# A change to a kernel

A Trainium2 kernel in Tile. Each change is traced through the code before it is run; then its result is given, and at the end why.

## The inputs

From the reference program:

~~~python
D_MODEL = 1024
BATCH = 1
SEQ = 512
DEPTH = 4
N_MIXERS = 3
EPS = 1e-6
N_POOL_LAYERS = (DEPTH + 2) // 3
N_GDN_LAYERS = (DEPTH + 1) // 3
N_MLA_LAYERS = DEPTH // 3
POOL_WIDTH = 2 * D_MODEL
POOL_WINDOWS = (2, 4, 8, 16)
POOL_GROUP = POOL_WIDTH // len(POOL_WINDOWS)
GDN_HEADS = 8
GDN_DK = 128
GDN_DV = 256
GDN_CONV = 4
GDN_CHUNK = 64
GDN_QK = GDN_HEADS * GDN_DK
GDN_V = GDN_HEADS * GDN_DV
GDN_CONV_CH = 2 * GDN_QK + GDN_V
GDN_IN = 2 * GDN_QK + 2 * GDN_V + 2 * GDN_HEADS
MLA_HEADS = 16
MLA_NOPE = 128
MLA_ROPE = 64
MLA_V = 128
MLA_Q_LORA = 768
MLA_KV_LORA = 512
MLA_QK = MLA_NOPE + MLA_ROPE
MLA_WIDTH = MLA_HEADS * MLA_V
MLA_IN = MLA_Q_LORA + MLA_KV_LORA + MLA_ROPE + MLA_WIDTH
ROPE_THETA = 10000.0
Q_BLOCK = 128
DEPTH_2 = 2
CHUNK = 64
QBLOCK = 128
MAX_STREAM_OFFSET = 4096
D_SSD = D_MODEL
SSD_HEADDIM = 64
SSD_HEADS = D_SSD // SSD_HEADDIM
SSD_GROUPS = 4
D_STATE = 128
SSD_CONV = 4
SSD_CHUNK = CHUNK
D_CONV = D_MODEL
CONF_KERNEL = 31
DIFF_HEADS = 8
def setup_inputs(seed=0):
    out = dict(first_inputs(seed))
    for name, value in second_inputs(seed + 1).items():
        if name != "x":
            out[name + "_2"] = value
    return out
def setup_inputs(seed=0):
    import zlib
    import numpy as np
    out = dict(_drawn_inputs(seed))
    spreads = {}
    factors = {'pool_scale': 3.197,
     'gdn_norm_g': 4.18,
     'mla_q_norm_g': 8.0,
     'mla_kv_norm_g': 8.0,
     'a_conv_b_2': 2.768,
     'a_d_skip_2': 2.899,
     'a_dw_b_2': 5.383,
     'a_ln_w_2': 4.267,
     'a_ln_b_2': 8.0,
     'c_q_norm_w_2': 5.064,
     'c_k_norm_w_2': 4.475,
     'c_lq1_2': 4.045,
     'c_lk1_2': 7.879,
     'c_lk2_2': 8.0,
     'c_subln_w_2': 3.91}
    for name, (base, spread) in spreads.items():
        noise = np.random.default_rng([zlib.crc32(name.encode()), seed]).standard_normal(out[name].shape)
        drawn = base * np.exp(spread * noise) if base else spread * noise
        out[name] = __import__('jax').numpy.asarray(drawn.astype(out[name].dtype))
    for name, factor in factors.items():
        out[name] = (out[name] * factor).astype(out[name].dtype)
    return out
~~~

## The kernel

This version passes the check below. Parts that the changes do not touch are left out, as marked.

~~~python
import itertools
import math
from contextlib import ExitStack
import numpy as np
import concourse.bass as bass
import concourse.tile as tile
from concourse import mybir
F32 = mybir.dt.float32
F32R = mybir.dt.float32r
I32 = mybir.dt.int32
AF = mybir.ActivationFunctionType
ALU = mybir.AluOpType
AX = mybir.AxisListType
PSUM = bass.MemoryType.PSUM
DRAM = bass.MemoryType.DRAM
P = 128
S = 512
D = 1024
NC = S // P
EPS = 1e-6
LN_EPS = 1e-5
NEG = -1e30
WINDOWS = (2, 4, 8, 16)
LAM_INIT = 0.8 - 0.6 * math.exp(-0.3)
TWO_PI = 2.0 * math.pi
# ... lines 26 to 28 left out
MAGIC = 12582912.0
def _slabs(w, c):
    k, m = w.shape
    return np.ascontiguousarray(
        w.reshape(k // P, P, m // c, c).transpose(2, 1, 0, 3)
    ).reshape(m // c, P, (k // P) * c)
def _slabs_k(w, c, kh):
    k, m = w.shape
    kt = k // P
    return np.ascontiguousarray(
        w.reshape(kt // kh, kh, P, m // c, c).transpose(3, 0, 2, 1, 4)
    ).reshape(m // c * (kt // kh), P, kh * c)
def _cols(v):
    return np.asarray(v).reshape(-1, P).T
# ... lines 43 to 72 left out
def _rope_perm():
    return np.concatenate([np.arange(0, 16), np.arange(32, 48), np.arange(16, 32), np.arange(48, 64)])
def _pack(parts):
    off, o = {}, 0
    for n, a in parts:
        off[n] = (o, a.shape[1])
        o += a.shape[1]
    return off, np.ascontiguousarray(np.concatenate([a for _, a in parts], 1))
def layout(x):
# ... lines 82 to 120 left out
    def rows(v, r0):
        z = np.zeros((P, 1), np.float32)
        z[r0 : r0 + v.size, 0] = v.reshape(-1)
        return z
    a["l4"] = np.concatenate([f["c_lq1_2"][0], f["c_lk1_2"][0], f["c_lq2_2"][0], f["c_lk2_2"][0]]).reshape(1, 256)
    parts = [
# ... lines 127 to 134 left out
        ("qn", _cols(np.tile(f["c_q_norm_w_2"][0], 2))), ("kn", _cols(np.tile(f["c_k_norm_w_2"][0], 2))),
# ... lines 136 to 142 left out
TAGS = {"h": 16, "y": 36, "t": 8, "c": 6, "sq": 2, "r": 1, "rope": 3}
BANKS = {"mm": 3, "a": 2, "b": 2, "c": 1}
def weave(units, chain, per):
    for u in units:
        u()
        for _ in range(per):
            if next(chain, 0) == 0:
                break
    for _ in chain:
        pass
def chained(*gens):
    for g in gens:
        yield from g
class Net:
    def __init__(self, ctx, tc, a, poff, coff):
        self.tc, self.nc, self.a = tc, tc.nc, a
        nc = self.nc
        self.cp = ctx.enter_context(tc.tile_pool(name="cp", bufs=1))
        self.wp = ctx.enter_context(tc.tile_pool(name="wp", bufs=3))
        self.bp = ctx.enter_context(tc.tile_pool(name="bp", bufs=1))
        self.sp = ctx.enter_context(tc.tile_pool(name="sp", bufs=2))
        self.dp = ctx.enter_context(tc.tile_pool(name="dp", bufs=1, space=DRAM))
        self.pm = ctx.enter_context(tc.tile_pool(name="pm", bufs=4, space=PSUM))
# ... lines 166 to 168 left out
        par = self.cp.tile([P, npar], F32, name="par")
        nc.scalar.dma_start(par, a["params"])
        self.x = [self.cp.tile([P, S], F32, name=f"x{i}") for i in range(8)]
        for i in range(8):
            nc.sync.dma_start(self.x[i], a["xt"][i])
        con = self.cp.tile([P, ncon], F32, name="con")
        nc.gpsimd.dma_start(con, a["consts"])
        self.par, self.poff, self.con, self.coff = par, poff, con, coff
        self.ones = self.cp.tile([P, P], F32, name="ones")
# ... lines 178 to 180 left out
    def p(self, name, i=0, n=1):
        o, _ = self.poff[name]
        return self.par[:, o + i : o + i + n]
    def c(self, name):
        o, n = self.coff[name]
        return self.con[:, o : o + n]
    def cb(self, v):
        if v not in self.bias:
            t = self.cp.tile([P, 1], F32, name=f"cb{len(self.bias)}")
            self.nc.vector.memset(t, v)
            self.bias[v] = t
        return self.bias[v]
    def big(self, tag, dt=F32, shape=None):
        self.n += 1
        return self.bp.tile(shape or [P, S], dt, tag=tag, name=f"{tag}_{self.n}", bufs=TAGS[tag])
    def small(self, shape, tag, bufs, dt=F32):
        self.n += 1
        return self.sp.tile(shape, dt, tag=tag, name=f"{tag}_{self.n}", bufs=bufs)
    def ps(self, tag="mm"):
        self.n += 1
        return self.pm.tile([P, S], F32, tag=tag, name=f"ps{tag}{self.n}", bufs=BANKS[tag])
    def split(self, src, tag="y"):
        nc = self.nc
        hi, lo = self.big(tag, F32R), self.big(tag, F32R)
        nc.scalar.copy(hi, src)
        nc.vector.tensor_tensor(lo, src, hi.bitcast(F32), op=ALU.subtract)
        return hi, lo
    def split_scaled(self, src, g, tag):
        nc = self.nc
        hi, lo = self.big(tag, F32R), self.big(tag, F32R)
        nc.scalar.mul(hi, src, g)
        nc.vector.scalar_tensor_tensor(lo, src, g, hi.bitcast(F32), op0=ALU.mult, op1=ALU.subtract)
        return hi, lo
    def load_w(self, slab, f):
        nc = self.nc
        self.n += 1
        n = self.n
        raw = self.wp.tile([P, 1024], F32, tag="raw", name=f"wr{n}", bufs=2)
        nc.sync.dma_start(raw[:, :f], slab)
        hi = self.wp.tile([P, 1024], F32R, tag="hi", name=f"wh{n}", bufs=3)
        lo = self.wp.tile([P, 1024], F32R, tag="lo", name=f"wl{n}", bufs=3)
        nc.scalar.copy(hi[:, :f], raw[:, :f])
        self.rest.tensor_tensor(lo[:, :f], raw[:, :f], hi[:, :f].bitcast(F32), op=ALU.subtract)
        return hi, lo
    def mm3(self, ps, w, x, start, stop):
        nc = self.nc
        (wh, wl), (xh, xl) = w, x
        nc.tensor.matmul(ps, wh, xh, start=start, stop=False)
        nc.tensor.matmul(ps, wh, xl, start=False, stop=False)
        nc.tensor.matmul(ps, wl, xh, start=False, stop=stop)
    def proj(self, slabs, h, kt, c=P):
        wv = [
            [w[:, : kt * c].rearrange("p (k c) -> p k c", k=kt) for w in self.load_w(s, kt * c)] for s in slabs
        ]
        nk = kt * len(slabs)
        m = min(c, P)
        out = []
        for j in range(max(c // P, 1)):
            ps = self.ps()
            for k in range(nk):
                hi, lo = wv[k // kt]
                sl = slice(j * m, j * m + m)
                self.mm3(ps[:m], (hi[:, k % kt, sl], lo[:, k % kt, sl]), h[k], k == 0, k == nk - 1)
            out.append(ps)
        return out
    def projn(self, slabs, h, kt, c, emit):
        ws = []
        for slab in slabs:
            hi, lo = self.load_w(slab, kt * c)
            ws.append([w[:, : kt * c].rearrange("p (k c) -> p k c", k=kt) for w in (hi, lo)])
        nk = kt * len(slabs)
        for tp in range(2):
            ps = self.ps()
            for t in range(2):
                tok = slice((2 * tp + t) * P, (2 * tp + t) * P + P)
                for g in range(nk):
                    hi, lo = ws[g // kt]
                    xh, xl = h[g]
                    self.mm3(
                        ps[:, t * c : t * c + c], (xh[:, tok], xl[:, tok]), (hi[:, g % kt], lo[:, g % kt]),
                        g == 0, g == nk - 1,
                    )
            for t in range(2):
                emit(2 * tp + t, ps[:, t * c : t * c + c])
    def log_exp(self):
        self.tc.keep_in_program_order(self.nc.scalar.preload_act_table_set("natural_log_exp_and_others"))
    def silus(self, items):
        info = mybir.DependencyInfo(mybir.DependencyClass.Sync, mybir.DependencyReason.DATA)
        for t, _, kw in items:
            i = self.nc.scalar.activation(t, t, AF.Silu, **kw)
            if t is not items[-1][0]:
                self.tc.add_manual_dep(i.ins, items[-1][1].ins.name, info, reason="one table load for the batch")
        self.log_exp()
    def sq_add(self, acc, ap, scale=1.0, eng=None, tag="sq"):
        nc = self.nc
        if acc is None:
            acc = [None, None]
        if acc[1] is not None:
            if acc[0] is None:
                acc[0] = acc[1]
            else:
                (eng or nc.gpsimd).tensor_tensor(acc[0], acc[0], acc[1], op=ALU.add)
        acc[1] = self.big(tag)
        nc.scalar.activation(acc[1], ap, AF.Square, scale=scale)
        return acc
    def sq_sum(self, acc, bank, fold=True, eng=None):
        nc = self.nc
        a, q = acc
        if fold and a is not None:
            (eng or nc.gpsimd).tensor_tensor(q, a, q, op=ALU.add)
            a = None
        ps = self.ps(bank)
        if a is not None:
            nc.tensor.matmul(ps, self.ones, a, start=True, stop=False)
        nc.tensor.matmul(ps, self.ones, q, start=a is None, stop=True)
        return ps
    def rsqrt(self, ps, scale, eps, mul=1.0, tag="c"):
        nc = self.nc
        r = self.big(tag)
        nc.scalar.activation(r, ps, AF.Ln, bias=self.cb(eps), scale=scale)
        if mul == 1.0:
            nc.scalar.activation(r, r, AF.Exp, scale=-0.5)
        else:
            nc.scalar.activation(r, r, AF.Exp, scale=-0.5, bias=self.cb(math.log(mul)))
        return r
    def prep(self, i, g):
        return self.split_scaled(self.x[i], g, "h")
    def begin(self, g, final=False):
        self.h, self.acc, self.acc2 = [], None, None
        for i in range(8):
            self.h.append(self.prep(i, g(i)))
            self.residual_sq(i, final)
    def residual_sq(self, i, final):
        self.acc = self.sq_add(self.acc, self.x[i])
        if final:
            self.acc2 = self.sq_add(self.acc2, self.x[i], scale=self.p("final", i), tag="t")
    def newton(self, r, v):
        nc = self.nc
        nc.vector.tensor_tensor(v, v, r, op=ALU.mult)
        nc.vector.tensor_tensor(v, v, r, op=ALU.mult)
        nc.vector.scalar_tensor_tensor(r, v, 1.5, r, op0=ALU.add, op1=ALU.mult)
    def norm_r(self):
        self.log_exp()
        return self.norm_of(self.sq_sum(self.acc, "c", fold=False), "r")
    def norm_of(self, ps, tag):
        v = self.big("c")
        self.nc.vector.tensor_scalar(v, ps, -0.5 / D, -0.5 * EPS, op0=ALU.mult, op1=ALU.add)
        r = self.rsqrt(ps, 1.0 / D, EPS, tag=tag)
        self.newton(r, v)
        return r
    def tok_sums(self, src, rhs, out):
        for c in range(NC):
            self.nc.tensor.matmul(out[:, c], src[:, c * P : c * P + P], rhs, start=True, stop=True)
    def tok_r(self, r):
        pt = self.transpose4(r, "b")
        rn = self.small([P, 4], "rn", 1)
        self.nc.vector.tensor_copy(rn, pt.rearrange("p (c d) -> p c d", c=4)[:, :, 0])
        return rn
    def tok_rsqrt(self, v, tag, bufs=1):
        nc = self.nc
        r = self.small(list(v.shape), tag, bufs)
        nc.scalar.activation(r, v, AF.Ln)
        nc.scalar.activation(r, r, AF.Exp, scale=-0.5)
        nc.vector.tensor_scalar(v, v, -0.5, None, op0=ALU.mult)
        self.newton(r, v)
        return r
    def tok_scale(self, ps, rn, n, mul, tag, bufs=1):
        nc = self.nc
        shape = list(ps.shape)
        rb = rn.unsqueeze(2).to_broadcast(shape)
        v = self.small(shape, tag + "v", bufs)
        nc.vector.tensor_tensor(v, ps, rb, op=ALU.mult)
        nc.vector.tensor_tensor(v, v, rb, op=ALU.mult)
        nc.vector.tensor_scalar(v, v, 1.0 / n, EPS, op0=ALU.mult, op1=ALU.add)
        q = self.tok_rsqrt(v, tag, bufs)
        nc.vector.scalar_tensor_tensor(q, q, mul, rb, op0=ALU.mult, op1=ALU.mult)
        return q
    def apply_norm(self, x, g, r):
        nc = self.nc
        t = self.big("c")
        nc.vector.scalar_tensor_tensor(t, x, g, r, op0=ALU.mult, op1=ALU.mult)
        return self.split(t)
    def out_units(self, slabs, y, g, early=(), final=False):
        self.h, self.acc, self.acc2 = [], None, None
        held = {}
        def run(m, ps, parts, k, last):
            for slab, kt, c0, cols in parts:
                hi, lo = [
                    w[:, : kt * cols].rearrange("p (k c) -> p k c", k=kt)[:, :, c0 : c0 + P]
                    for w in (self.load_w(slab, kt * cols) if type(slab) is not tuple else slab)
                ]
                for i in range(kt):
                    self.mm3(ps, (hi[:, i], lo[:, i]), y[k], k == 0, last and k == len(y) - 1)
                    k += 1
        def first(m, tag):
            held[m] = self.ps(tag)
            run(m, held[m], slabs(m)[:1], 0, False)
        def unit(m):
            if m in held:
                ps = held.pop(m)
                run(m, ps, slabs(m)[1:], slabs(m)[0][1], True)
            else:
                ps = self.ps()
                run(m, ps, slabs(m), 0, True)
            self.nc.vector.tensor_tensor(self.x[m], ps, self.x[m], op=ALU.add)
            if g is not None:
                self.h.append(self.prep(m, g(m)))
                self.residual_sq(m, final)
        return [lambda m=m, t=t: first(m, t) for m, t in enumerate(early)], [lambda m=m: unit(m) for m in range(8)]
    def two_slabs(self, name):
        return lambda m: [(self.a[name][2 * m + i], 8, 0, P) for i in range(2)]
    def scaled(self, ps, r, tag="t", n=P):
        t = self.big(tag)
        self.last = self.nc.vector.tensor_tensor(t[:n], ps[:n], r[:n], op=ALU.mult)
        return t
    def silu_unit(self, slab, r):
        (ps,) = self.proj([slab], self.h, 8)
        z = self.scaled(ps, r)
        self.nc.scalar.activation(z, z, AF.Silu)
        return z
# ... lines 401 to 447 left out
    def softplus(self, out, src, bias, r0, n):
        nc = self.nc
        sl = slice(r0, r0 + n)
        t, u = self.big("c"), self.big("c")
        nc.scalar.activation(t[sl], src[sl], AF.Abs, bias=bias[sl])
        nc.scalar.activation(t[sl], t[sl], AF.Exp, scale=-1.0)
        nc.scalar.activation(t[sl], t[sl], AF.Ln, bias=self.cb(1.0)[sl])
        nc.vector.tensor_scalar(u[sl], src[sl], bias[sl], 0.0, op0=ALU.add, op1=ALU.max)
        nc.vector.tensor_tensor(out, u[sl], t[sl], op=ALU.add)
    def transpose4(self, src, bank):
        ps = self.ps(bank)
        n = src.shape[0]
        for c in range(NC):
            self.nc.tensor.transpose(ps[:, c * n : (c + 1) * n], src[:, c * P : (c + 1) * P], self.c("ident")[:n, :n])
        return ps
    def cumsums(self, gn, nh):
        nc = self.nc
        ps = self.ps("b")
# ... lines 466 to 471 left out
        nc.tensor.matmul(v2, self.ones, gn, start=True, stop=True)
        last = self.small([P, 4, nh], "last", 1)
# ... lines 474 to 477 left out
        hi, lo = self.big("rope", F32R, [16, S]), self.big("rope", F32R, [16, S])
# ... lines 479 to 481 left out
    def row_bcast(self, h, nh, rows, bank):
        ps = self.ps(bank)
        sel = self.small([16, P], "selr", 2, F32R)
        self.nc.vector.tensor_copy(sel[:nh], self.c("ident")[:nh, h : h + 1].to_broadcast([nh, P]))
        self.nc.tensor.matmul(ps, sel[:nh], rows[0][:nh], start=True, stop=False)
        self.nc.tensor.matmul(ps, sel[:nh], rows[1][:nh], start=False, stop=True)
        return ps
    def decay_t(self, gb, cs, h, tag):
        nc = self.nc
        d = self.big(tag)
        for c in range(NC):
            sl = slice(c * P, c * P + P)
            nc.vector.scalar_tensor_tensor(
                d[:, sl], gb[:, sl], cs[:, c, h : h + 1], self.c("maskt"), op0=ALU.subtract, op1=ALU.add
            )
        nc.scalar.activation(d, d, AF.Exp)
        return d
    def gdn(self, gnext):
# ... lines 500 to 502 left out
        def conv_unit(ct, tag="t"):
            (ps,) = self.proj([a["gdn_in"][ct]], self.h, 8)
            return conv(ct, self.scaled(ps, r), tag)
        (ps,) = self.proj([a["gdn_ba"][0]], self.h, 8, 64)
# ... lines 507 to 516 left out
        pt = self.transpose4(ab, "b")
# ... lines 518 to 520 left out
        cs, last, rows = self.cumsums(abn[:, :, 32:40], 8)
# ... lines 522 to 527 left out
        nc.vector.tensor_tensor(kd, last, cs, op=ALU.subtract)
# ... lines 529 to 531 left out
        def k_unit(hd):
            sil[hd] = conv_unit(8 + hd, "y")
            if hd % 4 == 3:
                self.silus([sil[i] for i in range(hd - 3, hd + 1)])
                for i in range(hd - 3, hd + 1):
                    sil[i] = sil[i][0]
# ... lines 538 to 572 left out
        units = [lambda hd=hd: k_unit(hd) for hd in range(8)]
# ... lines 574 to 577 left out
        def head_units(hd):
            st = heads[hd] = {}
            items = []
            def conv_in(ct):
                items.append(conv_unit(ct))
            def gate(i):
                (ps,) = self.proj([a["gdn_in"][32 + hd * 2 + i]], self.h, 8)
                items.append((self.scaled(ps, r, "y"), self.last, {}))
                if i == 0:
                    return
                self.silus(items)
                st["q"], _, _, st["g0"], st["g1"] = [it[0] for it in items]
                st["v"] = [self.big("y", shape=[P, 2, 256]) for _ in range(2)]
                for k in range(2):
                    pt = self.transpose4(items[1 + k][0], "c")
                    for j in range(2):
                        nc.vector.tensor_tensor(
                            st["v"][j][:, :, k * P : k * P + P],
                            pt[:, j * 256 : j * 256 + 256].rearrange("p (c d) -> p c d", c=2),
                            sk[:, hd, 2 * j : 2 * j + 2].unsqueeze(2).to_broadcast([P, 2, P]), op=ALU.mult,
                        )
# ... lines 599 to 673 left out
        for _ in solve(0):
# ... lines 675 to 677 left out
        for hd in range(2, 8):
# ... lines 679 to 683 left out
    def inverse(self, grp, mt, xt):
        nc = self.nc
        B = 16
        R = B * 16 * P
        hs = range(grp * 4, grp * 4 + 4)
        def full(d):
            return d[: P * 16 * P].rearrange("(p h i) -> p h i", p=P, h=16)
        def diag(d):
            return (
                d.rearrange("(b r) -> b r", b=8)[:, :R]
                .rearrange("b (j h k) -> b h j k", j=B, h=16)[:, :, :, :B]
            )
        if grp == 0:
            self.d1 = self.dp.tile([8 * (R + B)], F32, tag="d1", name="d1")
            self.d2 = [self.dp.tile([8 * (R + B)], F32, tag=f"d2{s}", name=f"d2{s}") for s in range(2)]
# ... lines 699 to 703 left out
        for n, hd in enumerate(hs):
# ... lines 705 to 720 left out
        xs, xts = [self.big("y") for _ in hs], [self.big("y") for _ in hs]
# ... lines 722 to 732 left out
        def second(l, n, hd, t1):
            p3 = self.ps("b")
            for c in range(NC):
                sl = slice(c * P, c * P + P)
                nc.tensor.matmul(p3[:, sl], t1[:, sl], xts[n][:, sl], start=True, stop=True)
            if l < 2:
                p2 = self.ps("b")
                for c in range(NC):
                    sl = slice(c * P, c * P + P)
                    nc.tensor.matmul(p2[:, sl], xts[n][:, sl], t1[:, sl], start=True, stop=True)
                nc.vector.tensor_tensor(xs[n], xs[n], p2, op=ALU.subtract)
            nc.vector.tensor_tensor(xts[n], xts[n], p3, op=ALU.subtract)
# ... lines 745 to 764 left out
        for n, hd in enumerate(hs):
# ... lines 766 to 776 left out
        for out, q, add in ((sin, 0.0, 0.0), (cos, 0.25, math.pi / 2)):
# ... lines 778 to 790 left out
    def rope(self, src, cos, sin, mask, tag):
        nc = self.nc
        sh, t = self.big("c"), self.big(tag)
        nc.vector.stream_shuffle(sh, src, mask)
        nc.vector.tensor_tensor(sh, sh, sin, op=ALU.mult)
        nc.vector.tensor_tensor(t, src, cos, op=ALU.mult)
        nc.vector.tensor_tensor(t, t, sh, op=ALU.add)
        return t
    def softmax_rows(self, ps, n, scale):
        nc = self.nc
        st = self.small([P, 4], "smx", 8)
        nc.vector.tensor_reduce(st[:, 0:1], ps[:, :n], axis=AX.X, op=ALU.max, negate=True)
        nc.vector.tensor_scalar(st[:, 1:2], st[:, 0:1], scale, None, op0=ALU.mult)
        pr = self.big("c")
        nc.scalar.activation(pr[:, :n], ps[:, :n], AF.Exp, bias=st[:, 1:2], scale=scale, accum_out=st[:, 2:3])
        nc.vector.reciprocal(st[:, 3:4], st[:, 2:3])
        return pr, st[:, 3:4]
    def pv(self, ptile, vN, vsl):
        nc = self.nc
        po = self.ps("c")
        for kb in range(NC):
            nc.tensor.matmul(
                po[:, kb * P :], vN[kb][:, vsl], ptile[kb][:, kb * P :], start=kb == 0, stop=kb == NC - 1
            )
        return po
    def transpose_rows(self, pr, nb, qb, ptile):
        nc = self.nc
        pt = self.ps("b")
        for kb in range(nb):
            sl = slice(kb * P, kb * P + P)
            nc.tensor.transpose(pt[:, sl], pr[:, sl], self.c("ident"))
        for kb in range(nb):
            (nc.scalar.copy if kb % 2 == 0 else nc.vector.tensor_copy)(
                ptile[kb][:, qb * P : qb * P + P], pt[:, kb * P : kb * P + P]
            )
    def mla(self, gnext):
# ... lines 827 to 829 left out
        acc = None
# ... lines 831 to 833 left out
        for m in range(6):
            (ps,) = self.proj([a["mla_in"][m]], self.h, 8)
            acc = self.sq_add(acc, ps)
            cq.append(self.split_scaled(ps, self.p("qng", m), "y"))
        (acc, sq) = acc
        nc.gpsimd.tensor_tensor(sq, acc, sq, op=ALU.add)
        pn = self.ps("c")
        pn = pn[:, :4].rearrange("p (c n) -> p c n", c=4)
        self.tok_sums(sq, self.ones[:, 0:1], pn)
        qs = self.tok_scale(pn, self.tok_r(r), 768, 192.0**-0.5, "qs")
        acc = None
        for m in range(6, 10):
            (ps,) = self.proj([a["mla_in"][m]], self.h, 8)
            c.append(self.scaled(ps, r, "y"))
            acc = self.sq_add(acc, c[-1])
        rk = self.rsqrt(self.sq_sum(acc, "c"), 1.0 / 512, EPS)
        (ps,) = self.proj([a["mla_in"][10]], self.h, 8)
        kr = self.rope(self.scaled(ps, r), cos, sin, mask, "rope")
        for i in range(4):
            ckv.append(self.apply_norm(c[i], self.p("kvg", i), rk))
        sg = []
        for m in range(16):
            (ps,) = self.proj([a["mla_in"][11 + m]], self.h, 8)
            sg.append((self.scaled(ps, r, "y"), self.last, {}))
            if m % 8 == 7:
                self.silus(sg[m - 7 : m + 1])
        sg = [z[0] for z in sg]
        state = {"v": None}
        def units(hp, st):
            def v(vg):
                if vg == 0:
                    state["v"] = [self.big("h") for _ in range(4)]
                vN = state["v"]
                self.projn(
                    [a["mla_uv"][hp + vg]], ckv, 4, 256,
                    lambda t, ps: nc.scalar.copy(vN[t][:, vg * 256 : vg * 256 + 256], ps),
                )
            def q(i):
                (ps,) = self.proj([a["mla_uq"][hp * 3 + i]], cq, 6)
                t = self.big("t")
                nc.scalar.copy(t, ps)
                st["q"].append(self.rope(t, cos, sin, mask, "t") if i == 2 else t)
            def k():
                for ps in self.proj([a["mla_uk"][hp]], ckv, 4, 256):
                    t = self.big("t")
                    nc.scalar.copy(t, ps)
                    st["k"].append(t)
            st.update(q=[], k=[])
            us = [lambda: q(0), lambda: q(1), lambda: q(2), k]
            if hp % 2 == 0:
                us = us + [lambda: v(0), lambda: v(1)] if hp == 0 else [lambda: v(0), lambda: v(1)] + us
            return us
        def attend(hp, st, vN):
            q, k = st["q"], st["k"]
            for i in range(2):
                hd = hp * 2 + i
                rs = slice(i * 64, i * 64 + 64)
                pt = [self.big("h") for _ in range(4)]
                prev = None
                for qb in range(NC):
                    n = (qb + 1) * P
                    sl = slice(qb * P, n)
                    ps = self.ps("a")
                    nc.tensor.matmul(ps[:, :n], q[i][:, sl], k[i][:, :n], start=True, stop=False)
                    nc.tensor.matmul(ps[:, :n], q[2][rs, sl], kr[rs, :n], start=False, stop=True)
                    nc.vector.tensor_tensor(ps[:, sl], ps[:, sl], self.c("maskq"), op=ALU.add)
                    pr, rcp = self.softmax_rows(ps, n, qs[:, qb])
                    nc.vector.tensor_scalar(pr[:, :n], pr[:, :n], rcp, None, op0=ALU.mult)
                    if prev is not None:
                        self.transpose_rows(*prev)
                    prev = (pr, qb + 1, qb, pt)
                    yield 1
                self.transpose_rows(*prev)
                yield 1
                vs = slice((hd % 4) * P, (hd % 4) * P + P)
                po = self.pv(pt, vN, vs)
                nc.vector.tensor_tensor(sg[hd], po, sg[hd], op=ALU.mult)
                yield 1
        chain = iter(())
        for hp in range(8):
            st = {}
            us = units(hp, st)
            weave(us, chain, 12 // len(us) + 1)
            chain = attend(hp, st, state["v"])
        y = [self.split(z) for z in sg[:14]]
        early, rest = self.out_units(self.two_slabs("mla_out"), y, gnext, ["mm"] * 3)
        weave(early, chain, 4)
        y += [self.split(z) for z in sg[14:]]
        for u in rest:
            u()
    def final_begin(self):
        nc = self.nc
        r = self.norm_r()
        ps = self.sq_sum(self.acc2, "c", fold=False)
        t = self.big("c")
        nc.vector.tensor_tensor(t, r, r, op=ALU.mult)
        nc.vector.tensor_tensor(t, ps, t, op=ALU.mult)
        r2 = self.norm_of(t, "rope")
        nc.vector.tensor_tensor(r2, r2, r, op=ALU.mult)
        return r, r2
    def final_x(self, i, r):
        self.nc.vector.scalar_tensor_tensor(
            self.x[i], self.x[i], self.p("final", i), r, op0=ALU.mult, op1=ALU.mult
        )
    def even(self, gnext):
        nc, a = self.nc, self.a
        rf, r = self.final_begin()
        self.rest = nc.gpsimd
        W = lambda i: a["ssd_in"][i]
        u = []
        def plain(slab, tag="t"):
            (ps,) = self.proj([slab], self.h, 8)
            return self.scaled(ps, r, tag)
        zs = []
        def glu(t):
            v = plain(W(24 + t), "y")
            z = plain(W(32 + t))
            nc.scalar.activation(z, z, AF.Tanh, scale=0.5)
            nc.vector.scalar_tensor_tensor(v, z, 1.0, v, op0=ALU.add, op1=ALU.mult)
            zs.append(v)
        hdw = self.p("dw", 0, 31 * 8)
        nc.vector.tensor_scalar(hdw, hdw, 0.5, None, op0=ALU.mult)
        def dwconv():
            for t in range(8):
                acc = self.big("y")
                u.append(acc)
                dw = lambda k: hdw[:, k * 8 + t : k * 8 + t + 1]
                z = zs[t]
                nc.scalar.activation(acc, z, AF.Identity, scale=dw(30), bias=self.p("dwb", t))
                for k in range(30):
                    s = 30 - k
                    nc.vector.scalar_tensor_tensor(
                        acc[:, s:], z[:, : S - s], dw(k), acc[:, s:], op0=ALU.mult, op1=ALU.add
                    )
                    yield 1
        dwc = dwconv()
        def bg(n):
            for _ in range(n):
                next(dwc, 0)
        for t in range(8):
            glu(t)
            if t:
                bg(8)
            self.final_x(t, rf)
        self.log_exp()
        (ps,) = self.proj([a["ssd_dt"][0]], self.h, 8, 16)
        pd = self.scaled(ps, r, n=16)
        ab = self.big("t", shape=[64, S])
        nc.vector.memset(ab, 0.0)
        self.softplus(ab[0:16], pd, self.p("sdtb"), 0, 16)
        ea = self.small([P, 1], "ea", 1)
        nc.scalar.activation(ea, self.p("salog"), AF.Exp)
        nc.vector.tensor_scalar(ab[32:48], ab[0:16], ea[0:16], -1.0, op0=ALU.mult, op1=ALU.mult)
        pt = self.transpose4(ab, "b")
        abn = self.small([P, 4, 64], "abn", 1)
        nc.vector.tensor_copy(abn, pt[:, :256].rearrange("p (c i) -> p c i", c=4))
        cs, last, rows = self.cumsums(abn[:, :, 32:48], 16)
        el = self.small([P, 4, 16], "e0", 1)
        nc.scalar.activation(el, last, AF.Exp)
        ds = self.small([P, 4, 16], "e1", 1)
        nc.vector.tensor_tensor(ds, last, cs, op=ALU.subtract)
        nc.scalar.activation(ds, ds, AF.Exp)
        dtn = abn[:, :, 0:16]
        def xbc(ct):
            t = plain(W(8 + ct))
            return self.conv4(t, lambda k: self.p("aconv", k * 16 + ct), self.p("aconvb", ct))
        y = []
        def group_units(g, st):
            def za(i):
                z = plain(W(2 * g + i))
                return z, self.last, {}
            def f(name, fn):
                def go():
                    st[name] = fn()
                    if name == "z1":
                        self.silus(list(st.values()))
                        for k in st:
                            st[k] = st[k][0]
                return go
            return [
                f("b", lambda: xbc(8 + g)), f("c", lambda: xbc(12 + g)), f("x0", lambda: xbc(2 * g)),
                f("x1", lambda: xbc(2 * g + 1)), f("z0", lambda: za(0)), f("z1", lambda: za(1)),
            ]
        def ssd(g, st):
            bT, cT, xs, za = st["b"], st["c"], [st["x0"], st["x1"]], [st["z0"], st["z1"]]
            pt = self.transpose4(bT, "c")
            bN = self.big("c")
            nc.scalar.copy(bN, pt)
            xd = [self.big("y", shape=[P, 2, 256]) for _ in range(2)]
            xdd = [self.big("y", shape=[P, 2, 256]) for _ in range(2)]
            for i in range(2):
                pt = self.transpose4(xs[i], "c")
                hs = slice(4 * g + 2 * i, 4 * g + 2 * i + 2)
                for c in range(NC):
                    o = xd[c // 2][:, c % 2, i * P : i * P + P].rearrange("p (h d) -> p h d", h=2)
                    o2 = xdd[c // 2][:, c % 2, i * P : i * P + P].rearrange("p (h d) -> p h d", h=2)
                    nc.vector.tensor_tensor(
                        o, pt[:, c * P : c * P + P].rearrange("p (h d) -> p h d", h=2),
                        dtn[:, c, hs].unsqueeze(2).to_broadcast([P, 2, 64]), op=ALU.mult,
                    )
                    nc.gpsimd.tensor_tensor(o2, o, ds[:, c, hs].unsqueeze(2).to_broadcast([P, 2, 64]), op=ALU.mult)
            yield 1
            states = []
            for c in range(NC - 1):
# ... lines 1038 to 1040 left out
                if c == 0:
                    nc.vector.tensor_copy(s2, pS[:, :256])
                else:
                    nc.vector.tensor_tensor(
                        s2.rearrange("p (h d) -> p h d", h=4), states[-1].rearrange("p (h d) -> p h d", h=4),
                        el[:, c, 4 * g : 4 * g + 4].unsqueeze(2).to_broadcast([P, 4, 64]), op=ALU.mult,
                    )
                    nc.vector.tensor_tensor(s2, pS[:, :256], s2, op=ALU.add)
                states.append(s2)
            pc = self.ps("c")
            for c in range(NC):
                sl = slice(c * P, c * P + P)
                nc.tensor.matmul(pc[:, sl], bT[:, sl], cT[:, sl], start=True, stop=True)
            cb = self.big("c")
            nc.scalar.copy(cb, pc)
            yield 1
            for i in range(2):
                po = self.ps("a")
                for hh in range(2):
                    hd = 4 * g + 2 * i + hh
                    gb = self.row_bcast(hd, 16, rows, "b")
                    w = self.decay_t(gb, cs, hd, "c")
                    nc.vector.tensor_tensor(w, w, cb, op=ALU.mult)
                    ce = self.big("c")
                    nc.scalar.activation(ce, gb, AF.Exp)
                    nc.gpsimd.tensor_tensor(ce, ce, cT, op=ALU.mult)
                    yield 1
                    rs = slice(hh * 64, hh * 64 + 64)
                    xsl = slice(i * P + hh * 64, i * P + hh * 64 + 64)
                    for c in range(NC):
                        sl = slice(c * P, c * P + P)
                        nc.tensor.matmul(po[rs, sl], xd[c // 2][:, c % 2, xsl], w[:, sl], start=True, stop=c == 0)
                        if c > 0:
                            nc.tensor.matmul(po[rs, sl], states[c - 1][:, xsl], ce[:, sl], start=False, stop=True)
                    yield 1
                nc.vector.scalar_tensor_tensor(
                    xs[i], xs[i], self.p("dskip", 2 * g + i), po, op0=ALU.mult, op1=ALU.add
                )
                nc.gpsimd.tensor_tensor(xs[i], xs[i], za[i], op=ALU.mult)
            acc = None
            for i in range(2):
                acc = self.sq_add(acc, xs[i])
            rg = self.rsqrt(self.sq_sum(acc, "c"), 1.0 / 256, EPS)
            for i in range(2):
                y.append(self.apply_norm(xs[i], self.p("ssdn", 2 * g + i), rg))
            yield 1
        chain = iter(())
        for g in range(4):
            st = {}
            us = group_units(g, st)
            def with_bg(f):
                f()
                bg(5)
            weave([lambda f=f: with_bg(f) for f in us], chain, 2)
            chain = ssd(g, st)
        zb = []
        def zb_unit(t):
            zb.append((plain(W(40 + t), "y"), self.last, {}))
            bg(8)
            if t == 7:
                self.silus(zb)
        weave([lambda t=t: zb_unit(t) for t in range(8)], chain, 2)
        for _ in dwc:
            pass
        early, rest = self.out_units(self.two_slabs("ssd_out"), y, gnext, ["mm"] * 3 + ["a"] * 2 + ["b"] * 2)
        self.rest = nc.gpsimd
        for f in early:
            f()
        acc = self.big("sq")
        nc.gpsimd.tensor_tensor(acc, u[0], u[1], op=ALU.add)
        for t in range(2, 7):
            nc.gpsimd.tensor_tensor(acc, acc, u[t], op=ALU.add)
        ps = self.ps("c")
        nc.tensor.matmul(ps, self.ones, acc, start=True, stop=False)
        nc.tensor.matmul(ps, self.ones, u[7], start=False, stop=True)
        acc = None
        for t in range(8):
            nc.vector.scalar_tensor_tensor(u[t], ps, -1.0 / D, u[t], op0=ALU.mult, op1=ALU.add)
            acc = self.sq_add(acc, u[t])
        rl = self.rsqrt(self.sq_sum(acc, "c", fold=False), 1.0 / D, LN_EPS)
        for t in range(8):
            nc.vector.tensor_tensor(u[t], u[t], rl, op=ALU.mult)
            nc.scalar.activation(u[t], u[t], AF.Silu, scale=self.p("lnw", t), bias=self.p("lnb", t))
            nc.vector.tensor_tensor(u[t], u[t], zb[t][0], op=ALU.mult)
            y.append(self.split(u[t]))
        self.rest = nc.vector
        for f in rest:
            f()
    def odd(self):
        nc, a = self.nc, self.a
        r = self.norm_r()
        rn = self.tok_r(r)
        cos, sin = self.rope_tables("pos2", "drope")
        mask = list(range(8, 16)) + list(range(8)) + list(range(16, 32))
        l4 = self.big("c", shape=[P, 4, 64])
        nc.gpsimd.dma_start(l4.rearrange("p a b -> p (a b)"), a["l4"].to_broadcast([P, 256]))
        pr = self.big("c", shape=[P, 2, 64])
        lm = self.small([P, 4], "lam", 1)
        for i in range(2):
            nc.vector.tensor_tensor(pr[:, i], l4[:, 2 * i], l4[:, 2 * i + 1], op=ALU.mult)
            nc.vector.tensor_reduce(lm[:, i : i + 1], pr[:, i], axis=AX.X, op=ALU.add)
        nc.scalar.activation(lm[:, 0:2], lm[:, 0:2], AF.Exp)
        nc.vector.tensor_tensor(lm[:, 2:3], lm[:, 1:2], lm[:, 0:1], op=ALU.subtract)
        nc.vector.tensor_scalar(lm[:, 2:3], lm[:, 2:3], -LAM_INIT, None, op0=ALU.add)
        nlam = lm[:, 2:3]
        def key(m):
            (ps,) = self.proj([a["dif_in"][m]], self.h, 8)
            t = self.scaled(ps, r)
            (_, sq) = self.sq_add(None, t)
            p2 = self.ps("c")
            nc.tensor.matmul(p2, self.c("b64"), sq, start=True, stop=True)
            rr = self.rsqrt(p2, 1.0 / 64, EPS, tag="t")
            nc.vector.scalar_tensor_tensor(t, t, self.p("kn"), rr, op0=ALU.mult, op1=ALU.mult)
            return self.rope(t, cos, sin, mask, "t")
        def query(m):
            (ps,) = self.proj([a["dif_in"][m]], self.h, 8)
            t = self.big("t")
            nc.scalar.mul(t, ps, self.p("qn"))
            (_, sq) = self.sq_add(None, ps)
            pn = self.ps("c")[:, :8].rearrange("p (c n) -> p c n", c=4)
            self.tok_sums(sq, self.c("b64")[:, 0:P:64], pn)
            qs = self.tok_scale(pn, rn, 64, 64.0**-0.5, "qs2", 2)
            return self.rope(t, cos, sin, mask, "t"), qs
        y = []
        state = {}
        def units(hd, st):
            def v(vg):
                if vg == 0:
                    state["v"] = [self.big("y") for _ in range(4)]
                vN = state["v"]
                self.projn(
                    [a["dif_v"][(hd // 2 + vg) * 2 + i] for i in range(2)], self.h, 4, 256,
                    lambda t, ps: nc.scalar.mul(vN[t][:, vg * 256 : vg * 256 + 256], ps, rn[:, t : t + 1]),
                )
            def f(name, fn):
                def go():
                    st[name] = fn()
                return go
            def gate(i):
                (ps,) = self.proj([a["dif_in"][16 + hd + i]], self.h, 8)
                state["g"].append((self.scaled(ps, r, "y"), self.last, {}))
                if i == 3:
                    self.silus(state["g"])
            us = [
                f("q", lambda: query(hd)), f("k", lambda: key(8 + hd)),
            ]
            if hd % 4 == 0:
                state["g"] = []
                us = [lambda: v(0), lambda: v(1)] + [lambda i=i: gate(i) for i in range(4)] + us
            return us
        def attend(hd, st, vN, sg):
            (q, qs), k = st["q"], st["k"]
            pt = [self.big("y") for _ in range(4)]
            prev = None
            for qb in range(NC):
                n = (qb + 1) * P
                sl = slice(qb * P, n)
                pm = []
                for m in range(2):
                    rs = slice(m * 64, m * 64 + 64)
                    ps = self.ps("a")
                    nc.tensor.matmul(ps[:, :n], q[rs, sl], k[rs, :n], start=True, stop=True)
                    nc.vector.memset(ps[0:64, n - 64 : n], NEG)
                    pm.append(self.softmax_rows(ps, n, qs[:, qb, m : m + 1]))
                (p0, r0), (p1, r1) = pm
                nc.vector.tensor_scalar(p1[:, :n], p1[:, :n], r1, nlam, op0=ALU.mult, op1=ALU.mult)
                nc.vector.scalar_tensor_tensor(p0[:, :n], p0[:, :n], r0, p1[:, :n], op0=ALU.mult, op1=ALU.add)
                if prev is not None:
                    self.transpose_rows(*prev)
                prev = (p0, qb + 1, qb, pt)
                yield 1
            self.transpose_rows(*prev)
            yield 1
            vs = slice((hd % 4) * P, (hd % 4) * P + P)
            po = self.pv(pt, vN, vs)
            ro = self.rsqrt(self.sq_sum(self.sq_add(None, po), "b"), 1.0 / P, EPS, mul=1.0 - LAM_INIT)
            t = self.big("c")
            nc.vector.scalar_tensor_tensor(t, po, self.p("subln"), ro, op0=ALU.mult, op1=ALU.mult)
            nc.vector.tensor_tensor(t, t, sg, op=ALU.mult)
            y.append(self.split(t))
            yield 1
        chain = iter(())
        for hd in range(8):
            st = {}
            weave(units(hd, st), chain, 2)
            chain = attend(hd, st, state["v"], state["g"][hd % 4][0])
        last = [self.load_w(a["dif_out2"], D)]
        def slabs(m):
            return [(a["dif_out"][m], 7, 0, P), (last[0], 1, m * P, D)]
        early, rest = self.out_units(slabs, y, None, ["mm"] * 3)
        weave(early, chain, 4)
        for u in rest:
            u()
LAYERS = ("p0", "g1", "m2", "p3", "e", "o")
def body(tc, a, out, poff, coff, layers=LAYERS):
    with ExitStack() as ctx:
        net = Net(ctx, tc, a, poff, coff)
        gfa = net.small([P, 8], "gfa", 1)
        tc.nc.vector.tensor_tensor(gfa, net.p("final", 0, 8), net.p("anorm", 0, 8), op=ALU.mult)
        gains = {
            "e": lambda i: gfa[:, i : i + 1], "o": lambda i: net.p("cnorm", i), None: None,
        }
        for l in range(4):
            gains[LAYERS[l]] = lambda i, l=l: net.p("norm", l * 8 + i)
        net.begin(gains[layers[0]], layers[0] == "e")
        for n, l in enumerate(layers):
            g = gains[layers[n + 1] if n + 1 < len(layers) else None]
            if l[0] == "p":
                net.pool(int(l[1]) // 3, g)
            elif l[0] == "g":
                net.gdn(g)
            elif l[0] == "m":
                net.mla(g)
            elif l == "e":
                net.even(g)
            elif l == "o":
                net.odd()
        for i in range(8):
            tc.nc.sync.dma_start(out[i], net.x[i])
def kernel(**inputs):
    import concourse.bacc as _bacc
    from concourse.bass_utils import run_bass_kernel_spmd as _run
    arrays, poff, coff = layout(inputs)
    nc = _bacc.Bacc("TRN2", target_bir_lowering=False, num_devices=1)
    aps, feed = {}, {}
    for name, v in arrays.items():
        feed[f"in_{name}_dram"] = v
        aps[name] = nc.dram_tensor(f"in_{name}_dram", v.shape, mybir.dt.from_np(v.dtype), kind="ExternalInput").ap()
    out = nc.dram_tensor("out_0_dram", (8, P, S), F32, kind="ExternalOutput").ap()
# ... lines 1270 to 1275 left out
~~~

## The check

Each version is built for the chip and then run in the instruction-level simulator with its race detector on. The run must end, and the outputs must be finite and agree with the reference within bounds. A version can fail by a data race, a semaphore race, a deadlock, NaN or inf, wrong values, a read of memory that it has not written, or a refusal by the build. The simulator fills memory that was never written with NaN and refuses most reads of bytes that still belong to an earlier tile. Tile gives a tile its slot at its first write; tiles of one tag take their slots in the order in which the code first writes them, while other ready work may be reordered; a deadlock over slots is found when the kernel is built.

## Change 1, to the kernel above

~~~diff
--- before.py
+++ after.py
@@ -966,6 +966,12 @@
                         acc[:, s:], z[:, : S - s], dw(k), acc[:, s:], op0=ALU.mult, op1=ALU.add
                     )
                     yield 1
+                if t == 1:
+                    usum.append(self.big("sq"))
+                    nc.gpsimd.tensor_tensor(usum[0], u[0], u[1], op=ALU.add)
+                elif 1 < t < 7:
+                    nc.gpsimd.tensor_tensor(usum[0], usum[0], u[t], op=ALU.add)
+        usum = []
         dwc = dwconv()
         def bg(n):
             for _ in range(n):
@@ -1063,7 +1069,7 @@
                     nc.vector.tensor_tensor(w, w, cb, op=ALU.mult)
                     ce = self.big("c")
                     nc.scalar.activation(ce, gb, AF.Exp)
-                    nc.gpsimd.tensor_tensor(ce, ce, cT, op=ALU.mult)
+                    nc.vector.tensor_tensor(ce, ce, cT, op=ALU.mult)
                     yield 1
                     rs = slice(hh * 64, hh * 64 + 64)
                     xsl = slice(i * P + hh * 64, i * P + hh * 64 + 64)
@@ -1076,11 +1082,11 @@
                 nc.vector.scalar_tensor_tensor(
                     xs[i], xs[i], self.p("dskip", 2 * g + i), po, op0=ALU.mult, op1=ALU.add
                 )
-                nc.gpsimd.tensor_tensor(xs[i], xs[i], za[i], op=ALU.mult)
+                nc.vector.tensor_tensor(xs[i], xs[i], za[i], op=ALU.mult)
             acc = None
             for i in range(2):
                 acc = self.sq_add(acc, xs[i])
-            rg = self.rsqrt(self.sq_sum(acc, "c"), 1.0 / 256, EPS)
+            rg = self.rsqrt(self.sq_sum(acc, "c", eng=nc.vector), 1.0 / 256, EPS)
             for i in range(2):
                 y.append(self.apply_norm(xs[i], self.p("ssdn", 2 * g + i), rg))
             yield 1
@@ -1106,18 +1112,17 @@
         self.rest = nc.gpsimd
         for f in early:
             f()
-        acc = self.big("sq")
-        nc.gpsimd.tensor_tensor(acc, u[0], u[1], op=ALU.add)
-        for t in range(2, 7):
-            nc.gpsimd.tensor_tensor(acc, acc, u[t], op=ALU.add)
         ps = self.ps("c")
-        nc.tensor.matmul(ps, self.ones, acc, start=True, stop=False)
+        nc.tensor.matmul(ps, self.ones, usum[0], start=True, stop=False)
         nc.tensor.matmul(ps, self.ones, u[7], start=False, stop=True)
-        acc = None
+        mu = self.big("c")
+        nc.scalar.mul(mu, ps, 1.0 / D)
+        ps = self.ps("c")
         for t in range(8):
-            nc.vector.scalar_tensor_tensor(u[t], ps, -1.0 / D, u[t], op0=ALU.mult, op1=ALU.add)
-            acc = self.sq_add(acc, u[t])
-        rl = self.rsqrt(self.sq_sum(acc, "c", fold=False), 1.0 / D, LN_EPS)
+            nc.vector.tensor_tensor(u[t], u[t], mu, op=ALU.subtract)
+            (_, sq) = self.sq_add(None, u[t], tag="c")
+            nc.tensor.matmul(ps, self.ones, sq, start=t == 0, stop=t == 7)
+        rl = self.rsqrt(ps, 1.0 / D, LN_EPS)
         for t in range(8):
             nc.vector.tensor_tensor(u[t], u[t], rl, op=ALU.mult)
             nc.scalar.activation(u[t], u[t], AF.Silu, scale=self.p("lnw", t), bias=self.p("lnb", t))
@@ -1164,31 +1169,26 @@
         y = []
         state = {}
         def units(hd, st):
-            def v(vg):
-                if vg == 0:
-                    state["v"] = [self.big("y") for _ in range(4)]
-                vN = state["v"]
+            def v():
+                vN = state["v"] = [self.big("y", shape=[P, 2, 256]) for _ in range(2)]
                 self.projn(
-                    [a["dif_v"][(hd // 2 + vg) * 2 + i] for i in range(2)], self.h, 4, 256,
-                    lambda t, ps: nc.scalar.mul(vN[t][:, vg * 256 : vg * 256 + 256], ps, rn[:, t : t + 1]),
+                    [a["dif_v"][hd + i] for i in range(2)], self.h, 4, 256,
+                    lambda t, ps: nc.scalar.mul(vN[t // 2][:, t % 2], ps, rn[:, t : t + 1]),
                 )
+            def gate(i):
+                if i == 0:
+                    state["g"] = []
+                (ps,) = self.proj([a["dif_in"][15 + hd + i]], self.h, 8)
+                state["g"].append((self.scaled(ps, r, "y"), self.last, {}))
+                if i == 1:
+                    self.silus(state["g"])
             def f(name, fn):
                 def go():
                     st[name] = fn()
                 return go
-            def gate(i):
-                (ps,) = self.proj([a["dif_in"][16 + hd + i]], self.h, 8)
-                state["g"].append((self.scaled(ps, r, "y"), self.last, {}))
-                if i == 3:
-                    self.silus(state["g"])
-            us = [
-                f("q", lambda: query(hd)), f("k", lambda: key(8 + hd)),
-            ]
-            if hd % 4 == 0:
-                state["g"] = []
-                us = [lambda: v(0), lambda: v(1)] + [lambda i=i: gate(i) for i in range(4)] + us
-            return us
-        def attend(hd, st, vN, sg):
+            us = [f("q", lambda: query(hd)), f("k", lambda: key(8 + hd))]
+            return ([v] if hd % 2 == 0 else [lambda: gate(0), lambda: gate(1)]) + us
+        def attend(hd, st, vN):
             (q, qs), k = st["q"], st["k"]
             pt = [self.big("y") for _ in range(4)]
             prev = None
@@ -1211,19 +1211,20 @@
                 yield 1
             self.transpose_rows(*prev)
             yield 1
-            vs = slice((hd % 4) * P, (hd % 4) * P + P)
-            po = self.pv(pt, vN, vs)
+            vs = slice((hd % 2) * P, (hd % 2) * P + P)
+            po = self.pv(pt, [vN[t // 2][:, t % 2] for t in range(4)], vs)
             ro = self.rsqrt(self.sq_sum(self.sq_add(None, po), "b"), 1.0 / P, EPS, mul=1.0 - LAM_INIT)
             t = self.big("c")
             nc.vector.scalar_tensor_tensor(t, po, self.p("subln"), ro, op0=ALU.mult, op1=ALU.mult)
-            nc.vector.tensor_tensor(t, t, sg, op=ALU.mult)
+            nc.vector.tensor_tensor(t, t, state["g"][hd % 2][0], op=ALU.mult)
             y.append(self.split(t))
             yield 1
         chain = iter(())
         for hd in range(8):
             st = {}
-            weave(units(hd, st), chain, 2)
-            chain = attend(hd, st, state["v"], state["g"][hd % 4][0])
+            us = units(hd, st)
+            weave(us, chain, 7 // len(us) + 1)
+            chain = attend(hd, st, state["v"])
         last = [self.load_w(a["dif_out2"], D)]
         def slabs(m):
             return [(a["dif_out"][m], 7, 0, P), (last[0], 1, m * P, D)]
~~~

### Trace

1. Diff in order.
 - `dwconv`: after tap channel t=1, `usum[0]` is taken from SBUF tag `sq` and written as u[0]+u[1]; t=2..6 add into it. `usum = []` precedes `dwc = dwconv()`.
 - `ssd`: the `ce*cT` and `xs[i]*za[i]` multiplies move from GpSimd to Vector.
 - `ssd`: `sq_sum(acc, "c", eng=nc.vector)` moves the fold add to Vector.
 - `even` tail: the local `acc` sum disappears; the mean matmul reads `usum[0]`; `mu` (tag `c`) is written by ScalarE; a second PSUM tile of tag `c` collects eight squares of SBUF tag `c`.
 - `odd` units: `v` makes two `[P,2,256]` tiles of tag `y` per two heads; gates move to odd heads, slab index `15 + hd + i`.
 - `odd` attend: V views by `t // 2`, `t % 2`; the gate is read from `state["g"]` late; weave count is `7 // len(us) + 1`.

2. When `usum[0]` is first written. Each channel of `dwconv` yields 30 times. The glu loop calls `bg(8)` for t=1..7, which is 56 advances. In group g=0 the first unit calls `bg(5)`, advances 57 to 61. The 60th stops at the last yield of channel 1; the 61st resumes past it, runs the `t == 1` branch and goes on into channel 2. So `self.big("sq")` is called and written in the first unit of g=0. `u` holds u[0], u[1] (and u[2] afterwards), and `usum` was bound before the generator ran, so names and contents are sound. All operands are SBUF, which GpSimd may read.

3. When `usum[0]` is last used. Channels 2..6 add into it. Total taps are 240: 56 in glu, 120 in the four groups (6 units × 5 × 4), 64 in the zb units. The t=6 branch runs past tap 210, in the zb loop. The last read is `nc.tensor.matmul(ps, self.ones, usum[0], start=True, stop=False)`, after the zb weave and after `early`. One `sq` slot is therefore occupied from g=0's first unit to that matmul.

4. How many `sq` slots exist? `TAGS = {... "sq": 2 ...}`, and `big` passes `bufs=TAGS[tag]`. The diff leaves that line alone. One slot remains for everything between.

5. Who else takes `sq` in that interval? The end of `ssd`:
 `for i in range(2): acc = self.sq_add(acc, xs[i])`.
 First trip: acc is None, becomes `[None, None]`; `acc[1] = self.big("sq")`, call it A, written by Square.
 Second trip: `acc[1]` is A and `acc[0]` is None, so `acc[0] = acc[1]`, with no add; `acc[1] = self.big("sq")`, call it B, written by Square.
 Then `sq_sum` with fold=True: `tensor_tensor(q, a, q)` reads A and B and writes B. A is released only after this add, which reads B. A and B must both be held. With `usum[0]` that makes three tiles on two slots.

6. Is ssd(0) really inside the interval? `chain = ssd(g, st)` is made at the end of g=0 and drained by `weave` in g=1, after `usum[0]`'s first write. First writes of `sq` therefore go usum, A0, B0, A1, B1 and so on. usum takes one slot, once tiles from the earlier norm are released (their last readers are `norm_r` matmuls, already behind). A0 takes the other.

7. Could B0 find a slot another way? It needs either A0's release or usum's. A0's release needs the fold add, which needs B0. usum's release needs the mean matmul. Could the scheduler pull that matmul forward? It writes `ps = self.ps("c")`, and PSUM tag `c` has `BANKS["c"] = 1`. First writes of one tag follow the code, and the ssd(0) sum `self.ps("c")` comes earlier; its matmul reads B0. So the mean matmul stands behind B0. It also needs usum's complete value through u[6], so the release comes later still. The cycle closes: B0 waits on usum's release, which waits on the PSUM `c` tile of ssd(0), which waits on B0. No engine choice breaks it.

8. Was the former code free of this? It took `acc = self.big("sq")` only after all four ssd chains were drained, so A and B had both slots. Its later `sq_add` pairs came after the mean matmul had read the sum. The fault arises from the lengthened lifetime alone.

9. Vector moves in `ssd`. `ce`, `cT`, `xs[i]`, `za[i]` are SBUF F32 whole tiles; Vector may take them. The Trainium skill's VectorE page warns that same-engine read-after-write is not made safe by DRAIN; the semaphores here come from Tile's dependency tracking, so nothing is left unordered.

10. Tail of `even`. `mu` is written by ScalarE from PSUM before the second `ps("c")` is first written; the single bank passes on after `nc.scalar.mul`. Each `sq` has one matmul reader, so tag `c` with 6 slots needs `mu`, one or more squares and later `rl`. The group is start at t=0, stop at t=7, alone in its bank. The value is the same variance: u − sum/D, squared, summed. Closed.

11. `odd` indices. Old V slabs for hd=0 were 0..3 and for hd=4 were 4..7. New `hd + i` at hd=0,2,4,6 gives 0,1;2,3;4,5;6,7. `vs` uses hd % 2 within 256 columns. Gate slabs: hd=1 gives 16,17; hd=7 gives 22,23. Same coverage, matched to heads hd−1 and hd.

12. Late read of `state["g"]`. attend(0) runs in hd=1's weave: four units, per = 7 // 4 + 1 = 2. The gate is read on its 6th advance, after the third unit, while both gates are done after the second. attend(1) runs in hd=2's weave, three units, per 3, and `state["g"]` is rebound only at hd=3. `vN` was passed by value, so hd=2's new `v` does not replace it. At hd=7 the last chain reads `g[1]`. Closed. The `[P,2,256]` view `vN[t // 2][:, t % 2]` is `[P,256]`, and its slice to 128 columns fits `pv`.

13. Weighing. The `odd` rewrite and the new variance path hold. The slot cycle of steps 5 to 7 rests on printed lines (`"sq": 2`, `"c": 1`, `sq_add`, `sq_sum`), and no omitted line of `ssd` can remove the need for A and B together. It is certain on every schedule, and it should surface while the kernel is built, as a deadlock over slots of tag `sq`.

Verdict before the run: it deadlocks (chance of passing: 3 in 100).

### Result

The version deadlocked.

~~~text
DeadlockException: Deadlock detected!
Tile selr_2324_15016 (needed by I-15017, InstTensorCopy from kernel.py::485) is waiting for a slot of tag 'selr' of pool 'sp' (bufs=2); all of that tag's slots are held by selr_2307_14883, selr_2315_14948.
Tile sq_2271_14714 (needed by I-14715, InstActivation from kernel.py::284) is waiting for a slot of tag 'sq' of pool 'bp' (bufs=2); all of that tag's slots are held by sq_2193_14085, sq_2270_14712.
Tile t_2282_14765 (needed by I-14766, InstTensorTensor from kernel.py::394) is waiting for a slot of tag 't' of pool 'bp' (bufs=8); all of that tag's slots are held by t_2202_14166, t_2206_14209, t_2216_14335, t_2237_14439, t_2246_14505, t_2254_14570, t_2262_14636, t_2269_14696.
Tile psmm2319_14975 (needed by I-14976, InstMatmult from kernel.py::228) is waiting for a slot of tag 'mm' of pool 'pm' (bufs=3); all of that tag's slots are held by psmm2281_14740, psmm2302_14844, psmm2311_14910.
Tile wh2347_15168 (needed by I-15170, InstTensorCopy from kernel.py::222) is waiting for a slot of tag 'hi' of pool 'wp' (bufs=3); all of that tag's slots are held by wh2318_14971, wh2327_15039, wh2334_15099.
Tile wr2377_15336 (needed by I-15337, InstDMACopy from kernel.py::219) is waiting for a slot of tag 'raw' of pool 'wp' (bufs=2); all of that tag's slots are held by wr2347_15166, wr2368_15270.
If the tiles on a line above must be live at the same time, raise bufs= for their tag or give some of them another tag.
  line 1271, in kernel: with tile.TileContext(nc) as tc:
~~~

## Trying a fix

Steps 5 to 7 found it. On the `sq` line (bufs=2), `sq_2193_14085` fits `usum[0]`, `sq_2270_14712` is A, and waiting `sq_2271_14714`, needed by line 284's Square, is B. The repair must hold `usum[0]` outside `sq`; tag `r` idles after `final_x(7)`.

~~~diff
--- before.py
+++ after.py
@@ -968,5 +968,5 @@
                     yield 1
                 if t == 1:
-                    usum.append(self.big("sq"))
+                    usum.append(self.big("r"))
                     nc.gpsimd.tensor_tensor(usum[0], u[0], u[1], op=ALU.add)
                 elif 1 < t < 7:
~~~

`usum[0]` is first written at advance 61, after `final_x(7)`, the last read of `rf`, and last read by the mean matmul, before `norm_r` in `odd` writes the next `r`. Both `sq` slots return to A and B, with no space added. The risk is a use of `r` in left-out `conv4`; that is unlikely if `gdn` calls it too, since `gdn` holds its own norm throughout. A second fault hidden by the first remains possible. Chance of passing: 88 in 100.

The patched version passed the check.

The run confirms that `usum[0]` in tag `r` removes the deadlock and that it hid no second fault that the check can find; the patched version was not run on a chip. The patch cures the fault and adds no slot. It gives up a little freedom: the first add must wait until `final_x(7)` has read `rf`. The forecast guessed at left-out `conv4` and `gdn` lines; the run bears out only that the build finds slots. That the repair must hold `usum[0]` outside `sq` is too strong: raising `"sq"` to 3 would give the three tiles a slot each, untested, but only if another tag gave up the 2 KiB per partition, since the pools leave less than that free.

## Why change 1 failed

The rule that decides is the check's: a tile takes its slot at its first write, and tiles of one tag are first written in code order. A tag therefore needs as many slots as its tiles that must be live at once, and no reordering by the scheduler changes that. Before the change, `acc = self.big("sq")` stood after the last `ssd` chain, so each pair of squares had both slots to itself.

On a chip. The build stops while the instructions are being ordered, so no program exists and nothing reaches a chip.

The trace in hindsight. Steps 4 to 7 decided it: two `sq` slots, a pair live at once in `sq_add` and `sq_sum`, and the code order of first writes of PSUM tag `c`, which puts the mean's tile behind the sum of `ssd(0)` and closes the cycle. That order would hold with more banks too.

Recounted, these hold: 56 advances in glu, 120 in the groups, 64 in the zb loop, 240 in all; 11 yields in the printed lines of `ssd` against 12 advances in the next weave; slabs 0 to 7 and gates 16 to 23.

Step 6's order of `sq` writes passes over the left-out `conv4`; the message's holders bear it out. The patched version keeps the rest of the change, so the Vector moves, the variance path and the `odd` indices of steps 9 to 12 pass the simulator's check together; none was run alone.

To carry over. When a running sum is started earlier, inside interleaved work, count every tile of its tag that must be live together between its new first write and its last read. Compare that count with the tag's `bufs`, including pairs that a helper such as `sq_add` holds until its fold.
